# A change to a kernel

A Trainium2 kernel in Tile. Each change is traced through the code before it is run; then its result is given, and at the end why.

## The inputs

From the reference program:

~~~python
D_MODEL = 1024
BATCH = 1
SEQ = 512
DEPTH = 2
N_BRANCHES = 4
BRANCH_WIDTH = 256
HEAD_DIM = 64
N_HEADS = BRANCH_WIDTH // HEAD_DIM
N_IDX_HEADS = 4
IDX_DIM = 32
TOPK_MAX = 256
CONV_WIDTH = 3
CHUNK = 128
N_GROUPS = 4
GROUP_DIM = BRANCH_WIDTH // N_GROUPS
Q_BLOCK = 128
PLE_DIM = 256
ROPE_THETA = 10000.0
EPS = 1e-6
IDX_W_SCALE = (N_IDX_HEADS * IDX_DIM) ** -0.5
IN_SPLITS = (
    BRANCH_WIDTH, BRANCH_WIDTH, BRANCH_WIDTH,
    N_IDX_HEADS * IDX_DIM, IDX_DIM, N_IDX_HEADS,
    BRANCH_WIDTH, BRANCH_WIDTH, BRANCH_WIDTH,
    BRANCH_WIDTH, BRANCH_WIDTH, BRANCH_WIDTH,
    BRANCH_WIDTH, BRANCH_WIDTH,
    N_BRANCHES * BRANCH_WIDTH,
    N_BRANCHES * D_MODEL,
)
IN_COLS = sum(IN_SPLITS)
kernel_name = "hybrid_dsa_conv_stickbreak_gmlp_block"
_first_inputs = setup_inputs
_narrow_inputs = setup_inputs
~~~

The reference program's inputs, by name, type and shape:

~~~text
x: float32 [1, 512, 1024]
p: float32 [2, 1, 512, 256]
positions: int32 [1, 512]
g_pre: float32 [2, 1024]
w_in: float32 [2, 1024, 8100]
conv_w: float32 [2, 3, 256]
conv_b: float32 [2, 256]
ln_g: float32 [2, 256]
ln_b: float32 [2, 256]
w_spatial: float32 [2, 4, 128, 128]
b_spatial: float32 [2, 4, 128]
b_merge: float32 [2, 4096]
w_branch: float32 [2, 4, 256, 1024]
w_out: float32 [2, 1024, 1024]
g_post: float32 [2, 1024]
w_ple: float32 [2, 256, 1024]
w_ple_gate: float32 [2, 1024, 1024]
~~~

## The kernel

This version passes the check below. Parts that the changes do not touch are left out, as marked.

~~~python
import math
from contextlib import ExitStack
import numpy as np
import concourse.bass as bass
import concourse.tile as tile
from concourse import mybir
from concourse._compat import with_exitstack
from concourse.masks import make_identity
F32 = mybir.dt.float32
F32R = mybir.dt.float32r
BF16 = mybir.dt.bfloat16
I32 = mybir.dt.int32
AF = mybir.ActivationFunctionType
ALU = mybir.AluOpType
L = 2
S = 512
D = 1024
P = 128
NT = S // P
KT = D // P
W = 256
PLE = 256
EPS = 1e-6
IDX_SCALE = (4 * 32) ** -0.5
TOPK = 128
ROUNDS = TOPK // 8
QK_SCALE = 64 ** -0.5
MASKED = -3.0e38
TAKEN = -3.4028234663852886e38
BETWEEN = -3.2e38
FAR = -1.0e30
OFF = {}
_o = 0
for _n, _w in (("aq", 256), ("ak", 256), ("av", 256), ("iq", 128), ("ik", 32), ("iw", 4),
               ("bb", 256), ("bc", 256), ("bx", 256), ("cq", 256), ("ck", 256), ("cv", 256),
               ("du", 256), ("dv", 256), ("gate", 1024), ("merge", 4096)):
    OFF[_n] = (_o, _w)
    _o += _w
def _span(name, i=0, n=None):
    o, w = OFF[name]
    n = w if n is None else n
    return list(range(o + i, o + i + n))
TGROUPS = {
    "T1": _span("cv") + _span("iq") + _span("ik") + _span("iw"),
    "T2": _span("av") + _span("dv"),
}
CCOLS = {(n, c): _span(n, P * c, P) for n in ("aq", "ak", "cq", "ck", "bb", "bc", "bx", "du") for c in range(2)}
CCOLS.update({(f"gate{n}", c): _span("gate", W * n + P * c, P) for n in range(4) for c in range(2)})
MERGES = (1, 3, 2, 0)
PAIRED = ("T1", "T2", "Y0", "Y1", "G0")
def tiles_of(cols):
    return 4 if cols <= 256 else 2
def chunk_plan():
    plan, step = [], 0
    for l in range(L):
        here = []
        if l == 0:
            here = [("p", 1024, (k, 1), 0, 0) for k in range(L)]
        def tgroup(name, cols, steps):
            nonlocal step
            n = tiles_of(cols)
            for c in range(KT // n):
                first, last = step, step + steps - 1
                if name in PAIRED and (l, name) != (0, "T1"):
                    first, last = step + c // 2, step + c // 2 + 2
                here.append(("t", n * cols, (name, c), first, last))
            step += steps
        def ccols(*names):
            nonlocal step
            for a in names:
                here.append(("c", KT * P, a, step, step))
                step += 1
        def both(n):
            return [(n, 0), (n, 1)]
        tgroup("T1", 420, 4)
        ccols(*both("cq"), *both("ck"), *both("aq"), *both("ak"))
        for c in range(2):
            ccols(("bc", c), ("bx", c), ("bb", c))
        ccols(*both("du"))
        tgroup("T2", 512, 4)
        for n in MERGES:
            ccols(*both(f"gate{n}"))
        for n in MERGES:
            for h in range(2):
                here.append(("w", 1024, (n, h), step, step + 3))
                ccols(*((f"merge{n}", dt) for dt in range(4 * h, 4 * h + 4)))
        for h in range(2):
            tgroup(f"Y{h}", 512, 4)
        here.append(("p", 1024, (l, 0), step, step))
        step += 1
        for h in range(2):
            tgroup(f"G{h}", 512, 4)
        plan.append(here)
    return plan
PLAN = chunk_plan()
def lay_weights(w_in, w_branch, w_out, w_ple, w_ple_gate):
    parts = []
    def rows_in(a):
        return a.reshape(-1, P, a.shape[1]).transpose(1, 0, 2).reshape(P, -1)
    for l in range(L):
        for kind, n, arg, _, _ in PLAN[l]:
            if kind == "t":
                g, c = arg
                h = slice(512 * int(g[1]), 512 * int(g[1]) + 512) if g[0] in "YG" else None
                src = w_in[l][:, TGROUPS[g]] if h is None else (w_out if g[0] == "Y" else w_ple_gate)[l][:, h]
                r = P * tiles_of(src.shape[1])
                a = rows_in(src[r * c:r * c + r])
            elif kind == "c":
                g, c = arg
                cols = CCOLS[arg] if arg in CCOLS else _span("merge", D * int(g[5]) + P * c, P)
                a = rows_in(w_in[l][:, cols])
            elif kind == "w":
                a = rows_in(w_branch[l][arg[0]][:, 512 * arg[1]:512 * arg[1] + 512])
            else:
                a = rows_in(w_ple[arg[0]][:, 512 * arg[1]:512 * arg[1] + 512])
            assert a.shape == (P, n)
            parts.append(np.ascontiguousarray(a).reshape(-1))
    return np.concatenate(parts)
QB, TB, SB, RAWB, WB, LEAD = 10, 25, 24, 3, 6, 4
STICKD, MIX0, SELECT0, ATTEND0, RATES = 3, 3, 8, 5, (1, 2, 3, 2)
START = ("i Q f s0 r0 P00 P01 s1 h0 r1 p1 w P02 P03 E00 t0 h1 e0 E01 A10,11 s2 B10,11 t1 E02 r2 E10 w E03 h2 e1 P12 s3 "
         "E11 P13 m00 r3 w E12 t2 m10 e2 h3 E13 m01,11 t3 e3 w m20,21 m30,31 T0 T1 w m02,12,22,32 T2 m03,13,23,33")
WARM = 3
HOP, PE, STEP, SUMS, ROOT = "hop", "pe", "step", "sums", "root"
def split_steps(chunks):
    out = []
    for k, (_, _, _, first, _) in enumerate(chunks):
        free = chunks[k - WB][4] if k >= WB else -2
        s = max(first - LEAD, free + 1, out[-1][0] if out else -1)
        if [o[0] for o in out].count(s) >= 1:
            s += 1
        s = min(s, first - 1)
        late = free >= s or bool(out) and out[-1] == (s, True)
        assert free <= s and (not out or out[-1] <= (s, late))
        out.append((s, late))
    return out
@with_exitstack
def hybrid_kernel(ctx: ExitStack, tc: tile.TileContext, w, x, p_t, pos, inv_freq, rows, small, ws_t, b_sp, out):
    nc = tc.nc
    V, A, G = nc.vector, nc.scalar, nc.gpsimd
    consts = ctx.enter_context(tc.tile_pool(name="consts", bufs=1))
    stream = ctx.enter_context(tc.tile_pool(name="stream", bufs=1))
    qpool = ctx.enter_context(tc.tile_pool(name="qpool", bufs=QB))
    tpool = ctx.enter_context(tc.tile_pool(name="tpool", bufs=TB))
    spool = ctx.enter_context(tc.tile_pool(name="spool", bufs=SB))
    psum = ctx.enter_context(tc.tile_pool(name="psum", bufs=8, space=bass.MemoryType.PSUM))
    dram = ctx.enter_context(tc.tile_pool(name="dram", bufs=1, space=bass.MemoryType.DRAM))
    ctx.enter_context(tc.manual_schedule())
    def T(name, shape=(P, 512), dt=F32):
        return tpool.tile(list(shape), dt, tag="t", name=name)
    def Q(name, dt=F32R):
        return qpool.tile([P, 4, S], dt, tag="q", name=name)
    def halves_cm(name):
        q = Q(name)
        return q[:, 0:2], q[:, 2:4]
    def halves_tm(name):
        q = Q(name).rearrange("p (a k) (b f) -> p a (k b) f", a=2, b=2)
        return q[:, 0], q[:, 1]
    def stacked(name):
        return Q(name).rearrange("p t (n a f) -> p t n a f", n=4, a=2)
    def sm(name, n, dt=F32):
        return spool.tile([P, n], dt, tag="s", name=name)
    def bank(name):
        return psum.tile([P, 512], F32, tag="ps", name=name)
    def load(dst, src):
        nc.sync.dma_start(dst, src)
        return dst
# ... lines 168 to 170 left out
    raws, halves = {}, {}
    state = {"load": 0, "split": 0, "use": 0, "step": 0}
    def load_to(i):
        while state["load"] < min(i, len(chunks)):
            k = state["load"]
            n = chunks[k][1]
            raws[k] = stream.tile([P, 1024], F32, tag="raw", name=f"raw{k}", bufs=RAWB)
            for c in ((0, n // 2), (n // 2, n)) if k == 0 else ((0, n),):
                src = bass.AP(tensor=w.tensor, offset=w.offset + offs[k] + c[0], ap=[[n, P], [1, c[1] - c[0]]])
                load(raws[k][:, c[0]:c[1]], src)
            state["load"] += 1
    def split_chunk(k):
        n = chunks[k][1]
        h = stream.tile([P, 1024], F32R, tag="wh", name=f"wh{k}", bufs=WB)
        lo = stream.tile([P, 1024], F32R, tag="wl", name=f"wl{k}", bufs=WB)
# ... lines 186 to 195 left out
    def due(late):
        k = state["split"]
        while k < len(chunks) and when[k] == (state["step"], late):
            yield split_chunk(k)
            k += 1
            state["split"] = k
    def take(n=1):
        k = state["use"]
        state["use"] += n
        for c in chunks[k:k + n]:
            assert c[3] <= state["step"] + n
        return list(range(k, k + n))
    def mm3(ps, a, b, start, stop):
        (ah, al), (bh, bl) = a, b
        nc.tensor.matmul(ps, ah, bh, start=start, stop=False)
        nc.tensor.matmul(ps, ah, bl, start=False, stop=False)
        nc.tensor.matmul(ps, al, bh, start=False, stop=stop)
    ROWS = (slice(0, 64), slice(64, 128))
    def half_h(h, src, scale=None):
        if scale is None:
            A.copy(h, src)
        else:
            A.mul(h, src, scale)
    def half_l(h, lo, src, scale=None):
        if scale is None:
            V.tensor_tensor(lo, src, h.bitcast(F32), op=ALU.subtract)
        else:
            V.scalar_tensor_tensor(lo, src, scale, h.bitcast(F32), op0=ALU.mult, op1=ALU.subtract)
    def split(h, lo, src, scale=None):
        half_h(h, src, scale)
        yield HOP
        half_l(h, lo, src, scale)
    front, back, idle = [], [], []
    chained, weights_first = [False], [True]
    def rounds(live):
        waiting = []
# ... lines 232 to 244 left out
    def step(mm=None):
        splits = list(due(False)) if mm else []
        if chained[0]:
            waiting = rounds(list(front))
            waiting += rounds(splits + back)
        else:
            waiting = rounds(splits) if weights_first[0] else []
            waiting += rounds(front + ([] if weights_first[0] else splits) + back)
        waiting += rounds(list(idle))
        if mm:
# ... lines 255 to 258 left out
        if mm:
            state["step"] += 1
    def later(g, n):
        for _ in range(n):
            yield STEP
        yield from g
    def settle(gens):
        while any(g in q for g in gens for q in (front, back, idle)):
            step()
    xin = {}
    def load_x(t):
        for hf in range(2):
            if (t % 2, hf) == (0, 0):
                xin["q"] = Q(f"x{t}", F32)
            xin[t, hf] = load(xin["q"][:, t % 2 * 2 + hf], x[t * P:(t + 1) * P, hf * 512:(hf + 1) * 512])
    def row(l, o, name):
        t = spool.tile([P, D], F32, tag="row", name=name, bufs=1)
        return load(t, bass.AP(tensor=rows.tensor, offset=rows.offset + l * 2560 + o, ap=[[0, P], [1, D]]))
    line = spool.tile([1, D], F32, tag="row", name="line", bufs=1)
    load(line, bass.AP(tensor=rows.tensor, offset=rows.offset, ap=[[0, 1], [1, D]]))
    fline = load(consts.tile([1, 48], F32, name="fline"), bass.AP(tensor=inv_freq.tensor, offset=inv_freq.offset, ap=[[0, 1], [1, 48]]))
    lift = consts.tile([1, P], F32, name="lift")
# ... lines 281 to 283 left out
    zero = consts.tile([P, 512], BF16, name="zero")
    V.memset(zero, 0.0)
    cold = bank("cold")
    def warm(n):
        for _ in range(n):
            nc.tensor.matmul(cold, zero[:, :P], zero, start=True, stop=True)
# ... lines 290 to 292 left out
    freq = consts.tile([P, 48], F32, name="freq")
    praw = {}
    def load_pt(l):
        praw[l] = [load(T("praw"), p_t[l, :, k]) for k in range(2)]
# ... lines 297 to 306 left out
    prms = [load(consts.tile([P, 40], F32, name=f"prm{l}"), small[l]) for l in range(L)]
    posi = consts.tile([P, NT], I32, name="posi")
    nc.gpsimd.dma_start(posi, pos)
    ident = consts.tile([P, P], F32, name="ident")
    make_identity(nc, ident)
    neg_half = consts.tile([P, 1], F32, name="neg_half")
    G.memset(neg_half, -0.5)
    cosc = consts.tile([P, S], F32, name="cosc")
    sinc = consts.tile([P, S], F32, name="sinc")
    cos32 = consts.tile([P, NT, 2, 16], F32, name="cos32")
    sin32 = consts.tile([P, NT, 2, 16], F32, name="sin32")
    bias0 = consts.tile([P, P], F32, name="bias0")
    UNITS = ([(3, 0)], [(2, 0), (0, 384)], [(1, 0)])
    WIDTH = (512, 512, 256)
    where = {t: (u, c0) for u, ts in enumerate(UNITS) for t, c0 in ts}
    far = [consts.tile([P, 512], F32, name=f"far{u}") for u in range(2)]
    far.append(far[0][:, 256:])
    def make_tables():
        posf = sm("posf", NT)
        V.tensor_copy(posf, posi)
        ang = T("ang", (P, NT, 48))
        for t in range(NT):
            V.tensor_scalar(ang[:, t], freq, posf[:, t:t + 1], None, op0=ALU.mult)
        turn = T("turn", (P, NT, 48))
        big = 12582912.0
        V.tensor_scalar(turn, ang, float(np.float32(1.0 / (2.0 * math.pi))), None, op0=ALU.mult)
        V.tensor_scalar(turn, turn, big, None, op0=ALU.add)
        V.tensor_scalar(turn, turn, big, None, op0=ALU.subtract)
        c1 = 6.28125
        c2 = float(np.float32(math.floor((2 * math.pi - c1) * 2 ** 21) / 2 ** 21))
        c3 = float(np.float32(2 * math.pi - c1 - c2))
        for c in (c1, c2, c3):
            V.scalar_tensor_tensor(ang, turn, -c, ang, op0=ALU.mult, op1=ALU.add)
        lim = 3.1415925
        V.tensor_scalar(ang, ang, lim, -lim, op0=ALU.min, op1=ALU.max)
        turn2 = T("turn2", (P, NT, 48))
        V.tensor_scalar(turn2, ang, -1.0, None, op0=ALU.mult)
        V.tensor_tensor(turn2, ang, turn2, op=ALU.max)
        V.tensor_scalar(turn2, turn2, -1.0, float(np.float32(math.pi / 2)), op0=ALU.mult, op1=ALU.add)
        yield SUMS
        sn = T("sn", (P, NT, 48))
        A.activation(sn, ang, AF.Sin)
        cs = T("cs", (P, NT, 48))
        A.activation(cs, turn2, AF.Sin)
        yield SUMS
        s = slice(32, 48)
        V.tensor_scalar(sin32[:, :, 0], sn[:, :, s], -1.0, None, op0=ALU.mult)
        V.tensor_copy(sin32[:, :, 1], sn[:, :, s])
        for hf in range(2):
            V.tensor_copy(cos32[:, :, hf], cs[:, :, s])
        yield SUMS
        wide = [T(n, (P, NT, 4, 32)) for n in ("cwide", "swide")]
        for hf in range(4):
            V.tensor_copy(wide[0][:, :, hf], cs[:, :, 0:32])
            if hf % 2:
                V.tensor_scalar(wide[1][:, :, hf], sn[:, :, 0:32], -1.0, None, op0=ALU.mult)
            else:
                V.tensor_copy(wide[1][:, :, hf], sn[:, :, 0:32])
        yield PE
        turned = [turn_blocks("wtr", w.rearrange("p t a f -> p (t a f)")) for w in wide]
        yield STEP
        for d, ps in zip((cosc, sinc), turned):
            A.copy(d.rearrange("p (b s) -> p b s", b=4), ps)
    def make_masks():
        G.memset(bias0, 0.0)
        G.affine_select(out=bias0, in_=bias0, pattern=[[-1, P]], compare_op=ALU.is_ge, fill=FAR, base=0, channel_multiplier=1)
        for u in range(2):
            G.memset(far[u], 0.0)
            for t, c0 in UNITS[u]:
                dg = far[u][:, c0 + t * P:c0 + (t + 1) * P]
                G.affine_select(out=dg, in_=dg, pattern=[[-1, P]], compare_op=ALU.is_gt, fill=FAR, base=0, channel_multiplier=1)
    def rstd(v, parts, n):
        if len(parts) > 1:
            V.tensor_tensor(v, parts[0], parts[1], op=ALU.add)
            V.tensor_scalar(v, v, 1.0 / n, EPS, op0=ALU.mult, op1=ALU.add)
        else:
            V.tensor_scalar(v, parts[0], 1.0 / n, EPS, op0=ALU.mult, op1=ALU.add)
        yield HOP
        G.tensor_tensor(v, v, neg_half[:, :1].to_broadcast(list(v.shape)), op=ALU.pow)
    def rstd2(v, ss):
        V.scalar_tensor_tensor(v, ss[:, 1:2], 1.0 / D, ss[:, 0:1], op0=ALU.mult, op1=ALU.add)
        yield HOP
        G.tensor_tensor(v, v, neg_half[:, :1].to_broadcast(list(v.shape)), op=ALU.pow)
    def turn_blocks(name, src):
        ps = bank(name)
        for b in range(4):
            nc.tensor.transpose(ps[:, b * P:(b + 1) * P], src[:, b * P:(b + 1) * P], ident)
        return ps.rearrange("p (b s) -> p b s", b=4)
    hT = {}
    def new_hT():
        for q in range(2):
            hT[q] = (Q(f"hh{q}"), Q(f"hl{q}"))
    def split_turned(xT, t, ps, hops=1):
        s = slice(t * P, (t + 1) * P)
        for hf in range(2):
            half_h(xT[hf][0][:, :, s], ps[hf])
        for _ in range(hops):
            yield HOP
        for hf in range(2):
            half_l(xT[hf][0][:, :, s], xT[hf][1][:, :, s], ps[hf])
    def heads(x):
        return x.rearrange("p (n f) -> p n f", n=4)
    def weigh(out, v, j, n, wh, wl, start, stop):
        lhs = v[:, j, n].rearrange("p a f -> p (a f)")
        nc.tensor.matmul(out, lhs, wh, start=start, stop=False)
        nc.tensor.matmul(out, lhs, wl, start=False, stop=stop)
    def square(ps, dst):
        A.activation(T("junk"), ps, AF.Square, accum_out=dst)
    def tmm(ps, lhs, ks, t, cols, n, kts=range(KT), cs=slice(0, 512)):
        for kt in kts:
            h, lo = halves[ks[kt // n]]
            s = slice(kt % n * cols + cs.start, kt % n * cols + min(cs.stop, cols))
            mm3(ps, lhs(kt, t), (h[:, s], lo[:, s]), kt == 0, kt == KT - 1)
    def tgroup(lhs, cols, use, apart=None, finish=None):
        n = tiles_of(cols)
        ks = take(KT // n)
        for t in range(0, NT, 2) if apart is not None else ():
            banks = [bank("tg") for _ in range(2)]
            for hf in range(2):
                def mm():
                    for i in range(2):
                        tmm(banks[i][:, :cols], lhs, ks, t + i, cols, n, range(4 * hf, 4 * hf + 4))
                step(mm)
            front.append(use(t, banks[0]))
            front.append(later(use(t + 1, banks[1]), apart))
        for t in range(NT) if apart is None else ():
            if finish and t == NT - 1:
                for cs in (slice(0, 256), slice(256, 512)):
                    ps = bank("tg")
                    step(lambda: tmm(ps[:, :256], lhs, ks, t, cols, n, cs=cs))
                    front.append(finish(t, ps[:, :256], cs))
                continue
            ps = bank("tg")
            step(lambda: tmm(ps[:, :cols], lhs, ks, t, cols, n))
            front.append(use(t, ps))
    def ccol(use):
        k, = take()
        ps = bank("cc")
        step(lambda: cmm(ps, k))
        front.append(use(ps))
    def cmm(ps, k):
        h, lo = halves[k]
        for kt in range(KT):
            s = slice(kt * P, (kt + 1) * P)
            mm3(ps, (h[:, s], lo[:, s]), (hT[kt // 4][0][:, kt % 4], hT[kt // 4][1][:, kt % 4]), kt == 0, kt == KT - 1)
    def hlhs(kt, t):
        s = slice(t * P, (t + 1) * P)
        return hT[kt // 4][0][:, kt % 4, s], hT[kt // 4][1][:, kt % 4, s]
    xdram = dram.tile([S, D], F32, name="xdram")
    pdram = dram.tile([L * S, 512], F32, name="pdram")
    new_hT()
    def first(t):
        ss = sm("ss", 2)
        square(xin[t, 0], ss[:, 0:1])
        square(xin[t, 1], ss[:, 1:2])
        yield SUMS
        gp = gpre
        h = [T("h") for _ in range(2)]
        V.tensor_scalar(ss[:, 0:1], ss[:, 0:1], 1.0 / D, EPS, op0=ALU.mult, op1=ALU.add)
        r = sm("rs", 1)
        yield from rstd2(r, ss)
        yield ROOT
        for k in range(2):
            V.scalar_tensor_tensor(h[k], xin[t, k], r, gp[k], op0=ALU.mult, op1=ALU.mult)
        yield PE
        ps = [turn_blocks("htr", k) for k in h]
        yield STEP
        yield from split_turned(hT, t, ps)
    def run_to(g, what):
        for r in g:
            if r == what:
                break
    def split_next(n=1):
        for _ in range(n):
            for _ in split_chunk(state["split"]):
                pass
            state["split"] += 1
    banks = {}
    take(6)
    pts, pps = {}, {}
    def split_p(l, ks=(0, 1)):
        for k in ks:
            q = (T("ph", dt=F32R), T("pl", dt=F32R))
            pts.setdefault(l, []).append(q)
            for _ in split(q[0], q[1], praw[l][k]):
                pass
    def split_first():
        g = split_chunk(0)
        for k in range(2):
            split_p(0, (k,))
            next(g)
            next(g)
        for _ in g:
            pass
        state["split"] = 1
    def frequencies():
        ps = bank("freq")[:, :48]
        nc.tensor.matmul(ps, lift, fline, start=True, stop=True)
        V.tensor_copy(freq, ps)
    def ple_mm(ps, pts, k, t, ks=(0, 1)):
        h, lo = halves[k]
        s = slice(t * P, (t + 1) * P)
        for i in ks:
            cs = slice(512 * i, 512 * i + 512)
            mm3(ps, (pts[i][0][:, s], pts[i][1][:, s]), (h[:, cs], lo[:, cs]), i == 0, i == 1)
    def ple_out(l, t):
        o = T("ple")
        if l and t < 2:
            V.tensor_scalar(o, pps.pop((l, t)), 0.5, None, op0=ALU.mult)
        else:
            A.mul(o, pps.pop((l, t)), 0.5)
        nc.gpsimd.dma_start(pdram[l * S + t * P:l * S + (t + 1) * P, :], o)
    def some(*tcs):
        for t, c in tcs:
            h, lo = halves[2 + c]
            if t not in banks:
                banks[t] = bank("tg")
            for i in range(2):
                kt, s = 2 * c + i, slice(420 * i, 420 * i + 420)
                mm3(banks[t][:, :420], hlhs(kt, t), (h[:, s], lo[:, s]), kt == 0, kt == KT - 1)
    gs = [first(t) for t in range(NT)]
    tables = make_tables()
    for o in START.split():
        if o == "i":
            split_first()
        elif o == "Q":
            for t in range(NT):
                pps[0, t] = bank("ple")
                ple_mm(pps[0, t], pts[0], 0, t, (0,))
        elif o == "f":
            frequencies()
        elif o == "w":
            split_next()
        elif o[0] == "T":
            run_to(tables, SUMS)
        elif o[0] == "p":
            split_p(int(o[1]))
        elif o[0] == "P":
            l, t = int(o[1]), int(o[2])
            if l:
                pps[l, t] = bank("ple")
            ple_mm(pps[l, t], pts[l], l, t, (0, 1) if l else (1,))
        elif o[0] in "AB":
            for i in o[1:].split(","):
                l, t = int(i[0]), int(i[1])
                h, lo = halves[l]
                s = slice(t * P, (t + 1) * P)
                if o[0] == "A":
                    pps[l, t] = bank("ple")
                for k in range(2):
                    cs = slice(512 * k, 512 * k + 512)
                    if o[0] == "A":
                        nc.tensor.matmul(pps[l, t], pts[l][k][0][:, s], h[:, cs], start=k == 0, stop=False)
                        nc.tensor.matmul(pps[l, t], pts[l][k][1][:, s], h[:, cs], start=False, stop=False)
                    else:
                        nc.tensor.matmul(pps[l, t], pts[l][k][0][:, s], lo[:, cs], start=False, stop=k == 1)
        elif o[0] == "E":
            ple_out(int(o[1]), int(o[2]))
        elif o[0] == "m":
            some(*((int(i[0]), int(i[1])) for i in o[1:].split(",")))
        else:
            run_to(gs[int(o[1])], {"s": SUMS, "r": ROOT, "h": PE, "t": STEP, "e": None}[o[0]])
    make_masks()
    for prm in prms:
        V.tensor_scalar(prm[:, 8:40], prm[:, 8:40], 0.5, None, op0=ALU.mult)
    while when[state["split"]][0] < 4:
        split_next()
    state["step"] = 4
    t1_banks = banks
    back.append(later(tables, 2))
    for l in range(L):
        prm = prms[l]
        def conv_w(c, i):
            return prm[:, 3 * c + i:3 * c + i + 1]
        def conv_b(c):
            return prm[:, 6 + c:7 + c]
        def b_merge(n, dt):
            return prm[:, 8 + 8 * n + dt:9 + 8 * n + dt]
        qT, iqT, iws, bias, gates, raw, oT = {}, {}, {}, {}, {}, {}, {}
        def rope(dst, src, cs, sn, heads, t, name):
            half = cs.shape[-1]
            n = heads * 2 * half
            d3 = dst.rearrange("p (h f) -> p h f", h=heads)
            s3 = src.rearrange("p (h f) -> p h f", h=heads)
            c3 = cs[:, t].rearrange("p a f -> p (a f)")[:, None, :].to_broadcast([P, heads, 2 * half])
            V.tensor_tensor(d3, s3, c3, op=ALU.mult)
            tmp = T(name)[:, :n].rearrange("p (h f) -> p h f", h=heads)
            for a in range(2):
                s2 = sn[:, t, a][:, None, :].to_broadcast([P, heads, half])
                V.tensor_tensor(tmp[:, :, a * half:(a + 1) * half], s3[:, :, (1 - a) * half:(2 - a) * half], s2, op=ALU.mult)
            V.tensor_tensor(d3, d3, tmp, op=ALU.add)
        vc = stacked("vc")
        ikT = T("ikT", dt=F32R)
        def use_t1(t, ps):
            half_h(vc[:, t, :, 0], heads(ps[:, 0:256]))
            iw = sm("iw", 4)
            V.tensor_scalar(iw, ps[:, 416:420], IDX_SCALE, None, op0=ALU.mult)
            iws[t] = iw
            r = T("ir")
            rope(r[:, :160], ps[:, 256:416], cos32, sin32, 5, t, "ropei")
            yield HOP
            half_l(vc[:, t, :, 0], vc[:, t, :, 1], heads(ps[:, 0:256]))
            sk = T("isk")[:, :P].rearrange("p (a b f) -> p a b f", a=2, b=2)
            rk = r[:, 128:160]
            rk2 = rk[:, None, :].to_broadcast([P, 2, 32])
            if t:
                sq = T("isq", (P, 4, 2, 2, 32))
                rq = r[:, :128].rearrange("p (h f) -> p h f", h=4)
                for a in range(2):
                    A.copy(sq[:, :, 0, a].bitcast(F32R), rq)
            for a in range(2):
                A.copy(sk[:, a, 0].bitcast(F32R), rk)
            yield HOP
            if t:
                for a in range(2):
                    V.tensor_tensor(sq[:, :, 1, a], rq, sq[:, :, 0, a], op=ALU.subtract)
            V.tensor_tensor(sk[:, :, 1], rk2, sk[:, :, 0], op=ALU.subtract)
            yield STEP
            yield PE
            if t:
                tp = bank("iqtr")
                for h in range(4):
                    nc.tensor.transpose(tp[:, h * P:(h + 1) * P], sq[:, h].rearrange("p a b f -> p (a b f)"), ident)
            tk = bank("iktr")
            nc.tensor.transpose(tk[:, :P], sk.rearrange("p a b f -> p (a b f)"), ident)
            yield STEP
            if t:
                q = T("iqT", dt=F32R)
                A.copy(q, tp)
                iqT[t] = q
            V.tensor_copy(ikT[:, t * P:(t + 1) * P], tk[:, :P])
        if l:
            tgroup(hlhs, 420, use_t1, 1)
        else:
            for t in range(NT):
                front.append(later(use_t1(t, t1_banks[t]), t // 2))
        chained[0] = False
        cq, ck = Q("cq"), Q("ck")
        cql = [T(f"cql{h}", dt=F32R) for h in range(4)]
        def use_cq(c, ps):
            for b in range(2):
                half_h(cq[ROWS[b], 2 * c + b], ps[ROWS[b]], QK_SCALE)
            yield HOP
            for b in range(2):
                half_l(cq[ROWS[b], 2 * c + b], cql[2 * c + b][ROWS[b]], ps[ROWS[b]], QK_SCALE)
            yield HOP
            for b in range(2):
                for x in (cq[:, 2 * c + b], cql[2 * c + b]):
                    nc.gpsimd.dma_start(x[ROWS[1 - b]], x[ROWS[b]])
        def use_ck(c, ps):
            for b in range(2):
                half_h(ck[ROWS[b], 2 * c + b], ps[ROWS[b]])
            yield HOP
            for b in range(2):
                half_l(ck[ROWS[b], 2 * c + b], ck[ROWS[1 - b], 2 * c + b], ps[ROWS[b]])
        for use in (use_cq, use_ck):
            for c in range(2):
                ccol(lambda ps, use=use, c=c: use(c, ps))
        def stick(c, b):
            rs, n = ROWS[b], 2 * c + b
            z = {}
            def zmm(u):
                ps = bank("cz")
                for t, c0 in UNITS[u]:
                    o, ts = ps[:, c0:c0 + (t + 1) * P], slice(t * P, (t + 1) * P)
                    nc.tensor.matmul(o, cq[:, n, ts], ck[:, n, :(t + 1) * P], start=True, stop=False)
                    nc.tensor.matmul(o, cql[n][:, ts], ck[:, n, :(t + 1) * P], start=False, stop=True)
                return ps
            def turn(*js):
                ps, at, o = bank("ctr"), {}, 0
                for j in js:
                    at[j] = o
                    for t in range(j, NT):
                        u, c0 = where[t]
                        nc.tensor.transpose(ps[:, o:o + P], z[u][:, c0 + j * P:c0 + (j + 1) * P], ident)
                        o += P
                return ps[:, :o], at
            def halves_of(turned):
                for ps, at in turned:
                    wt = (T("cwh", dt=F32R), T("cwl", dt=F32R))
                    wh, wl = [w[:, :ps.shape[-1]] for w in wt]
                    half_h(wh, ps)
                    parts.append((wh, wl, at))
                yield HOP
                for (ps, _), (wh, wl, _) in zip(turned, parts):
                    half_l(wh, wl, ps)
            def weights():
                for wh, wl, at in parts:
                    for j, o in at.items():
                        s = slice(o, o + S - j * P)
                        weigh(av[:, j * P:], vc, j, n, wh[:, s], wl[:, s], j == 0, j == NT - 1)
            yield PE
            ps = zmm(0)
            yield STEP
            for u in range(3):
                w = slice(0, WIDTH[u])
                z[u], sp, up = T("cz"), T("csp"), T("cup")
                V.tensor_tensor(z[u][:, w], ps[:, w], far[u], op=ALU.add)
                yield HOP
                A.activation(sp[:, w], z[u][:, w], AF.Abs)
# ... lines 707 to 710 left out
                for t, c0 in UNITS[u]:
                    a, x = [q[:, c0:c0 + (t + 1) * P][:, ::-1] for q in (up, sp)]
                    V.tensor_tensor_scan(x, a, x, 0.0, op0=ALU.add, op1=ALU.add)
                V.tensor_tensor(z[u][:, w], z[u][:, w], sp[:, w], op=ALU.subtract)
                yield HOP
                A.activation(z[u][:, w], z[u][:, w], AF.Exp)
                if u < 2:
                    yield PE
                    ps = zmm(u + 1)
                yield STEP
            yield PE
            turned = [turn(0), turn(1)]
            yield STEP
            parts = []
            yield from halves_of(turned)
            yield PE
            turned = [turn(2, 3)]
            yield STEP
            yield PE
            av = bank("cav")
            weights()
            yield STEP
            parts = []
            yield from halves_of(turned)
            yield STEP
            yield PE
            weights()
            yield STEP
            if b == 0:
                raw[2, c] = T("oc")
            o = raw[2, c][rs]
            A.copy(o, av[64:])
            yield HOP
            V.tensor_tensor(o, av[:64], o, op=ALU.add)
        def start_stick():
            A.preload_act_table_set("natural_log_exp_and_others")
            yield STEP
        back.append(start_stick())
        sticks = [later(stick(c, b), STICKD * (2 * c + b)) for c in range(2) for b in range(2)]
        back.extend(sticks)
        weights_first[0] = False
        def use_a(ks, c, ps):
            r, x, y = T("ar"), T("ax"), T("ay")
            V.tensor_tensor(x, ps, sinc, op=ALU.mult)
            V.tensor_tensor(r, ps, cosc, op=ALU.mult)
            yield HOP
            for i in range(4):
                nc.gpsimd.dma_start(y[32 * (i ^ 1):32 * (i ^ 1) + 32], x[32 * i:32 * i + 32])
            yield STEP
            V.tensor_tensor(r, r, y, op=ALU.add)
            yield HOP
            if ks:
                for b in range(2):
                    half_h(kT[ROWS[b], 2 * c + b], r[ROWS[b]])
                yield HOP
                for b in range(2):
                    half_l(kT[ROWS[b], 2 * c + b], kTl[ROWS[b], 2 * c + b], r[ROWS[b]])
                yield HOP
                for b in range(2):
                    for x in (kT, kTl):
                        nc.gpsimd.dma_start(x[ROWS[1 - b], 2 * c + b], x[ROWS[b], 2 * c + b])
            else:
                for b in range(2):
                    qT[c, b] = T("qT", dt=F32R)
                    half_h(qT[c, b][ROWS[b]], r[ROWS[b]], QK_SCALE)
                yield HOP
                for b in range(2):
                    half_l(qT[c, b][ROWS[b]], qT[c, b][ROWS[1 - b]], r[ROWS[b]], QK_SCALE)
        kT, kTl = Q("kT"), Q("kTl")
        for ks in range(2):
            for c in range(2):
                ccol(lambda ps, ks=ks, c=c: use_a(ks, c, ps))
        rate = {"select": 0}
        def select():
            bias[0] = bias0
            for i in range(1, NT):
                n = (i + 1) * P
                cur = T("cur")
                for h in range(4):
                    if h % 2 == 0:
                        yield PE
                        ps = [bank("sc") for _ in range(2)]
                        for k in range(2):
                            nc.tensor.matmul(ps[k][:, :n], iqT[i][:, (h + k) * P:(h + k + 1) * P], ikT[:, :n], start=True, stop=True)
                        yield STEP
                    if h == 0:
                        V.tensor_scalar(cur[:, :n], ps[0][:, :n], 0.0, iws[i][:, 0:1], op0=ALU.max, op1=ALU.mult)
                    else:
                        r = T("relu")
                        A.activation(r[:, :n], ps[h % 2][:, :n], AF.Relu)
                        yield HOP
                        V.scalar_tensor_tensor(cur[:, :n], r[:, :n], iws[i][:, h:h + 1], cur[:, :n], op0=ALU.mult, op1=ALU.add)
                dg = cur[:, i * P:n]
                G.affine_select(out=dg, in_=dg, pattern=[[-1, P]], compare_op=ALU.is_ge, fill=MASKED, base=0, channel_multiplier=1)
                yield STEP
                done = 0
                for _ in range(ROUNDS):
                    if done >= rate["select"]:
                        done = 0
# ... lines 810 to 819 left out
        def attend():
            units = [(m2, n) for m2 in range(2) for n in range(4)]
            N = len(units)
            lg, pr, tr, av, pt = {}, {}, {}, {}, {}
            oT[0] = halves_cm("oTa")
            def blocks(m2):
                return [(j, (0, 1) if j <= 2 * m2 else (1,), 256 * j) for j in range(2 * m2 + 2)]
            for k in range(N + 3):
                while 1 <= k <= N and 2 * units[k - 1][0] + 1 not in bias:
                    yield STEP
                if k >= 3:
                    m2, n = units[k - 3]
                    c, rs, s = n // 2, slice(64 * (n % 2), 64 * (n % 2) + 64), slice(256 * m2, 256 * m2 + 256)
                    o, a = T("oa")[rs, :256], av.pop(k - 3)
                    A.copy(o, a[64:, :256])
                if 2 <= k < N + 2:
                    pt[k - 2] = []
                    for tp, w in tr[k - 2]:
                        pt[k - 2].append((T("pth", dt=F32R), T("ptl", dt=F32R)))
                        half_h(pt[k - 2][-1][0][:, :w], tp[:, :w])
                if 1 <= k < N + 1:
                    m2, _ = units[k - 1]
                    mx, total = sm("mx", 2), sm("total", 2)
                    pr[k - 1] = [(T("pr"), (2 * m2 + i + 1) * P) for i in range(2)]
                    for i, (e, w) in enumerate(pr[k - 1]):
                        V.tensor_tensor_reduce(out=e[:, :w], in0=lg[k - 1][i][:, :w], in1=bias[2 * m2 + i][:, :w], scale=1.0,
                                               scalar=TAKEN, op0=ALU.add, op1=ALU.max, accum_out=mx[:, i:i + 1])
                    V.tensor_scalar(mx, mx, -1.0, None, op0=ALU.mult)
                    yield HOP
                    for i, (e, w) in enumerate(pr[k - 1]):
                        A.activation(e[:, :w], e[:, :w], AF.Exp, bias=mx[:, i:i + 1], accum_out=total[:, i:i + 1])
                    yield HOP
# ... lines 852 to 900 left out
        def use_bc(c, ps):
            cur[c] = T("bc")
            A.copy(cur[c], ps)
            yield STEP
        def use_bx(c, ps):
            y, t = cur[c], T("bt")
            V.tensor_tensor(y, ps, y, op=ALU.mult)
            V.tensor_scalar(t, y, conv_w(c, 2), None, op0=ALU.mult)
            yield HOP
            for i in (1, 0):
                d = 2 - i
                V.scalar_tensor_tensor(t[:, d:], y[:, :S - d], conv_w(c, i), t[:, d:], op0=ALU.mult, op1=ALU.add)
            cur[c] = t
            yield STEP
        def use_bb(c, ps):
            t = cur[c]
            V.scalar_tensor_tensor(t, t, conv_b(c), ps, op0=ALU.add, op1=ALU.mult)
            raw[1, c] = t
            yield STEP
# ... lines 920 to 923 left out
        def use_du(c, ps):
            A.copy(du[c], ps)
            yield STEP
# ... lines 927 to 936 left out
        def prepare_ws():
            G.affine_select(out=ws, in_=ws, pattern=[[0, 4], [1, P]], compare_op=ALU.is_ge, fill=0.0, base=0, channel_multiplier=-1)
            yield HOP
            yield from split(wsT[0], wsT[1], ws)
# ... lines 941 to 1025 left out
                def mm():
                    cmm(ps, k)
                    wb = halves[kw]
                    for i in range(2):
                        s = slice(i * 512 + dt % 4 * P, i * 512 + dt % 4 * P + P)
                        mm3(z, (wb[0][:, s], wb[1][:, s]), (oT[n][0][:, i], oT[n][1][:, i]), i == 0, i == 1)
# ... lines 1032 to 1037 left out
        def load_res(t):
            for hf in range(2):
                res[t, hf] = load(T("res"), src[t * P:(t + 1) * P, hf * 512:(hf + 1) * 512])
        gpost = row(l, 1024, "gpost")
        y0, ssq = {}, {}
        def mlhs(kt, t):
            s = slice(t * P, (t + 1) * P)
            return mT[kt // 4][0][:, kt % 4, s], mT[kt // 4][1][:, kt % 4, s]
        def use_y0(t, ps):
            y0[t], ssq[t] = T("y0"), sm("ssq", 2)
            V.tensor_tensor(y0[t], ps, gpost[:, 0:512], op=ALU.mult)
            square(ps, ssq[t][:, 0:1])
            load_res(t)
            yield HOP
            V.tensor_scalar(ssq[t][:, 0:1], ssq[t][:, 0:1], 1.0 / D, EPS, op0=ALU.mult, op1=ALU.add)
# ... lines 1053 to 1068 left out
        for hf in range(2):
            xT[hf] = (Q(f"xh{hf}"), Q(f"xl{hf}"))
        def load_p():
            for k in range(2):
                pr = load(T("praw"), p_t[l, :, k])
                yield STEP
                q = (T("ph", dt=F32R), T("pl", dt=F32R))
                pts.append(q)
                yield from split(q[0], q[1], pr)
# ... lines 1078 to 1080 left out
        def project():
            k, = take()
            banks = [bank("ple") for _ in range(NT)]
            def mm():
                for t in range(NT):
                    ple_mm(banks[t], pts, k, t)
            step(mm)
            def use():
                for t in range(NT):
                    ple[t, 0] = T("ple")
                    A.mul(ple[t, 0], banks[t], 0.5)
                    yield HOP
            front.append(use())
        def xlhs(kt, t):
            h, lo = xT[kt // 4]
            s = slice(t * P, (t + 1) * P)
            return h[:, kt % 4, s], lo[:, kt % 4, s]
        more = l + 1 < L
        nxt = {"ss": {}}
        def finish(t, ps, cs):
            g = T("pg")[:, :cs.stop - cs.start]
            A.activation(g, ps, AF.Tanh, scale=0.5)
            yield HOP
            x1 = res[t, 1][:, cs]
            V.scalar_tensor_tensor(g, g, 1.0, ple[t, 1][:, cs], op0=ALU.add, op1=ALU.mult)
            V.tensor_tensor(x1, x1, g, op=ALU.add)
            nc.sync.dma_start(out[t * P:(t + 1) * P, 512 + cs.start:512 + cs.stop], x1)
# ... lines 1108 to 1145 left out
        for hf in range(2):
# ... lines 1147 to 1156 left out
def kernel(**inputs):
# ... lines 1158 to 1178 left out
    aps = [nc.dram_tensor(k, v.shape, mybir.dt.from_np(v.dtype), kind="ExternalInput").ap() for k, v in ins.items()]
    o = nc.dram_tensor("out_0", (S, D), F32, kind="ExternalOutput").ap()
# ... lines 1181 to 1185 left out
~~~

## The check

Each version is built for the chip and then run in the instruction-level simulator with its race detector on. The run must end, and the outputs must be finite and agree with the reference within bounds. A version can fail by a data race, a semaphore race, a deadlock, NaN or inf, wrong values, a read of memory that it has not written, or a refusal by the build. The simulator fills memory that was never written with NaN and refuses most reads of bytes that still belong to an earlier tile. Tile gives a tile its slot at its first write; tiles of one tag take their slots in the order in which the code first writes them, while other ready work may be reordered; a deadlock over slots is found when the kernel is built.

## Change 1, to the kernel above

~~~diff
--- before.py
+++ after.py
@@ -116,7 +116,7 @@
             assert a.shape == (P, n)
             parts.append(np.ascontiguousarray(a).reshape(-1))
     return np.concatenate(parts)
-QB, TB, SB, RAWB, WB, LEAD = 10, 25, 24, 3, 6, 4
+QB, TB, SB, RAWB, WB, LEAD = 10, 23, 24, 3, 6, 4
 STICKD, MIX0, SELECT0, ATTEND0, RATES = 3, 3, 8, 5, (1, 2, 3, 2)
 START = ("i Q f s0 r0 P00 P01 s1 h0 r1 p1 w P02 P03 E00 t0 h1 e0 E01 A10,11 s2 B10,11 t1 E02 r2 E10 w E03 h2 e1 P12 s3 "
          "E11 P13 m00 r3 w E12 t2 m10 e2 h3 E13 m01,11 t3 e3 w m20,21 m30,31 T0 T1 w m02,12,22,32 T2 m03,13,23,33")
~~~

### Trace

1. The diff has one hunk. It changes `TB` from 25 to 23 in `QB, TB, SB, RAWB, WB, LEAD = ...`. The only printed reader is `tpool = ctx.enter_context(tc.tile_pool(name="tpool", bufs=TB))`. Tag `"t"` therefore has 23 slots. QB, SB, RAWB, WB, the PSUM banks, the shapes and the indices keep their values.

2. Space: `T` makes tiles of at most 512 fp32 words; `(P, NT, 4, 32)` is also 512. `isq` is 4*2*2*32 = 512 words. A slot is 2 KiB per partition, so the pool falls from 50 KiB to 46 KiB. No space refusal can come from this. No operand, engine or dtype changes.

3. Does any index depend on `TB`? No printed line uses it besides the pool. Tiles are reached by handle, so a smaller pool cannot redirect a read. What remains is whether the live tiles fit in 23 slots, given `ctx.enter_context(tc.manual_schedule())` and first writes in code order.

4. The dense part of a layer starts after `back.extend(sticks)`. Number the next matmul steps from 0: aq0 0, aq1 1, ak0 2, ak1 3, bc0 4, bx0 5, bb0 6, bc1 7, bx1 8, bb1 9. `STICKD * (2 * c + b)` starts the sticks at 0, 3, 6 and 9. The bodies of `rounds` and `step` are partly left out; `yield STEP` is taken as ending a generator's turn and `yield PE` as moving it to the matmul part of that step.

5. One stick by relative step:
   - r0: `zmm(0)`, no tile.
   - r1: `z[u], sp, up = T("cz"), T("csp"), T("cup")`, 3 live, 1 kept.
   - r2: 4 live, 2 kept.
   - r3: 5 live, 3 kept.
   - r4: `turned = [turn(0), turn(1)]`, 3 live.
   - r5: `halves_of` writes two pairs `cwh`, `cwl` while all z are kept for `turned = [turn(2, 3)]`, so 7 live, then 4.
   - r6: `weights()` reads those 4.
   - r7: one pair, 2 live.
   - r8: `weights()` reads the pair.
   - r9: `raw[2, c] = T("oc")` for b == 0.

6. Step 8 by hand. Stick 0 is at r8 with 2 tiles, stick 1 at r5 with 7, stick 2 at r2 with 4: 13 in all. Stick 0's pair is read only after `yield PE`. Stick 1's z tiles are last read by `turn(2, 3)`, also after `yield PE`. Stick 2 writes its `sp` and `up` before its own PE part.

7. Other tiles across step 8: `cql[2]` is still read by stick 2's `zmm(2)` and `cql[3]` by stick 3, making 2. `ikT` and `iqT[1..3]` make 4, because `select` reads them. `qT[c, b]` makes 4, written by the aq uses and kept for attention. `raw[1, 0]` and the `bc` tile of c = 1, written by `use_bc` at step 8, make 2. The total is 13 + 2 + 4 + 4 + 2 = 25.

8. Could select already have released iqT? It is defined after the ak steps, and `SELECT0` is 8. How it is queued is not printed, but it cannot run before its definition, and every later i reads `ikT`. At most a tile or two would be missing while `cur` and `relu` replaced them.

9. A second place, step 11: stick 1 at r8 has 2, stick 2 at r5 has 7, stick 3 at r2 has 4. Adding `cql[3]` 1, index tiles 4, qT 4, `raw[2, 0]` 1 and `raw[1, 0..1]` 2 gives 25 again. Two places reach exactly the old pool size, so the old constant just fits.

10. With 23 slots, the 24th first write at step 8, a `cwl`, `csp` or `cup`, needs a slot whose last readers are the transposes and matmuls that the code writes after it, behind `yield PE`. Is there another tile to give up? The list in steps 6 and 7 has none whose last reader comes earlier. In the fixed code order the write waits on a release that stands behind it. A builder that let TensorE run ahead on its own could free stick 0's pair, since those matmuls do not need the waiting write; how far `manual_schedule` permits that is not shown.

11. Data safety: a slot is never handed over before its readers finish, so no race, stale read or wrong value follows from a smaller pool. START holds fewer tiles: 8 `ph`/`pl`, `praw` and `h` pairs, and tables.

12. Weighing: the only fault found is the shortage of two slots at steps 8 and 11 of each layer. The forecast is a slot deadlock found at the build; the doubt lies in the unprinted order of `rounds` and in the builder's freedom.

Verdict before the run: it deadlocks (chance of passing: 17 in 100).

### Result

The version deadlocked.

~~~text
DeadlockException: Deadlock detected!
Tile cwl_1692 (needed by I-1701, InstTensorTensor from kernel.py::221) is waiting for a slot of tag 't' of pool 'tpool' (bufs=23); all of that tag's slots are held by bsp_1556, bt_1189, bt_1369, cur_1594, cwh_1631, cwh_1691, cwh_1694, cwl_1632, cz_1436, cz_1500, du0_1426, du1_1427, ikT_548, iqT_789, iqT_792, lnp_1552, oc_1375, qT_1000, qT_936, qT_938, qT_998, wsh_1559, wsl_1560.
Tile tg_1680 (needed by I-1731, InstMatmult from kernel.py::210) is waiting for a slot of tag 'ps' of pool 'psum' (bufs=8); all of that tag's slots are held by cav_1619, ctr_1666, ctr_1671, sc_1675, sc_1676, tg_1563, tg_1564, tg_1679.
Tile raw31_1765 (needed by I-1766, InstDMACopy from kernel.py::166) is waiting for a slot of tag 'raw' of pool 'stream' (bufs=3); all of that tag's slots are held by raw28_1582, raw29_1635, raw30_1699.
If the tiles on a line above must be live at the same time, raise bufs= for their tag or give some of them another tag.
  line 1181, in kernel: with tile.TileContext(nc) as tc:
~~~

## Why change 1 failed

Another version passed the same check. Against the failing version (the hunks that bear on the fault; 9 others are left out):

~~~diff
--- before.py
+++ after.py
@@ -116,7 +117,7 @@
             assert a.shape == (P, n)
             parts.append(np.ascontiguousarray(a).reshape(-1))
     return np.concatenate(parts)
-QB, TB, SB, RAWB, WB, LEAD = 10, 23, 24, 3, 6, 4
+QB, TB, SB, RAWB, WB, LEAD = 10, 26, 24, 2, 6, 4
 STICKD, MIX0, SELECT0, ATTEND0, RATES = 3, 3, 8, 5, (1, 2, 3, 2)
 START = ("i Q f s0 r0 P00 P01 s1 h0 r1 p1 w P02 P03 E00 t0 h1 e0 E01 A10,11 s2 B10,11 t1 E02 r2 E10 w E03 h2 e1 P12 s3 "
          "E11 P13 m00 r3 w E12 t2 m10 e2 h3 E13 m01,11 t3 e3 w m20,21 m30,31 T0 T1 w m02,12,22,32 T2 m03,13,23,33")
~~~

The rule comes from the message: a write waits when all `bufs` slots of its tag are held. `TB` = 23 makes that wait circular. Each `stick` writes two `cwh`/`cwl` pairs while `z[0]` and `z[1]` wait for `turn(2, 3)`.

The 23 holders fit step 14, counting aq0 as 0. The likely assignment is:
- stick 3: two `cz`, `cwh_1691`, `cwh_1694`
- stick 2: `cwh_1631`, `cwl_1632`
- four `qT`, `ikT`, two `iqT`, `cur`
- two `bt`, `oc`, two `du`, `bsp`, `lnp`, `wsh`, `wsl`

With `cwl_1692` and the partner of `cwh_1694` the demand is 25, the old `TB`.

Stick 2's pair is freed only by `weights()` on TensorE. TensorE waits at I-1731 for `tg_1680`, because all eight PSUM banks are held. `ctr_1666` and `ctr_1671` likely wait for the two `half_l` subtractions, the first of which writes `cwl_1692`. That closes the ring across both pools. The `raw31_1765` line looks like a consequence.

`TB` = 26 in the repair restores the slots and cures the shortage. It also lowers `RAWB` from 3 to 2, so more `raw` slots were not the cure. The nine other hunks are not printed. The kernel before change 1 differs from the failing one only in `TB`, and there 25 slots covered the demand.

The build stops while the instructions are being ordered, so no program exists and nothing reaches a chip.

The trace in hindsight. Step 10 decided it in kind: a `cwl` write waiting on a reader behind `yield PE`. The place was wrong.

Step 5, "all z are kept for `turn(2, 3)`, so 7 live": `turn(2, 3)` reads only t = 2 and 3, in units 1 and 0, so `z[2]` is free and the count is 6. Step 6's "13 in all" is 12, and its claim that stick 1's z tiles are last read by `turn(2, 3)` is false for `z[2]`. Step 10's claim that no listed tile has an earlier last reader fails for the same tile: `turn(0)` and `turn(1)` read `z[2]` last, at r4. Step 7's "25" is 24. Step 9's "25 again" counts `z[2]` and leaves out `du0`, which `use_du` writes at step 11, so 25 stands there; "reach exactly the old pool size" is false for step 8 only, and step 14 reaches it too.

Step 12's "the only fault found is the shortage of two slots at steps 8 and 11" fails: the build stopped later, at the second T2 pair of banks (`tg_1679`, `tg_1680`), with both `du` tiles among the holders. TensorE running ahead likely carried the build past those steps. The full PSUM ring was missed. Steps 4 and 10 leaned on left-out scheduling.

To carry over. When a pool's `bufs` is lowered in a hand-staggered schedule, count live tiles at every stage, including later overlaps, and drop each tile after its last actual access, read or write. Then check whether the engine that would free a slot can itself be blocked on a full PSUM tag.
